# A change to a kernel

A Trainium2 kernel in Tile. Each change is traced through the code before it is run; then its result is given, and at the end why.

## The inputs

From the reference program:

~~~python
D_MODEL = 1024
BATCH = 1
SEQ = 1024
DEPTH = 2
DEC_BATCH = 8
DEC_SEQ = 1
PAST_LEN = 8192
PAGE_SIZE = 128
N_MIXERS = 2
EXPAND = 2
D_INNER = EXPAND * D_MODEL
A_EXPAND_RATIO = 128
A_HEADS = D_MODEL // A_EXPAND_RATIO
A_DK = A_EXPAND_RATIO
A_DV = D_INNER // A_HEADS
A_CHUNK = 64
B_CHUNK = 128
B_GROUPS = 8
B_DG = D_INNER // B_GROUPS
PLE_DIM = 256
N_A = (DEPTH + 1) // 2
N_B = DEPTH // 2
EPS = 1e-6
kernel_name = "hgrn2_chunkmlp_hybrid_step"
_drawn_inputs = setup_inputs
def setup_inputs(seed: int = 0) -> dict:
    key = jax.random.key(seed)
    ks = jax.random.split(key, 24)
    nrm = jax.random.normal
    f32 = jnp.float32
    return {
        "x_prompt": nrm(ks[0], (BATCH, SEQ, D_MODEL), f32),
        "x_sample": nrm(ks[1], (DEC_BATCH, DEC_SEQ, D_MODEL), f32),
        "state_hgrn": nrm(ks[2], (N_A, DEC_BATCH, A_HEADS, A_DK, A_DV), f32),
        "p_prompt": nrm(ks[3], (DEPTH, BATCH, SEQ, PLE_DIM), f32),
        "p_sample": nrm(ks[4], (DEPTH, DEC_BATCH, DEC_SEQ, PLE_DIM), f32),
        "norm_mix": 1.0 + 0.05 * nrm(ks[5], (DEPTH, D_MODEL), f32),
        "w_in_a": nrm(ks[6], (N_A, D_MODEL, 3 * D_INNER), f32) * D_MODEL ** -0.5,
        "lb_logits": nrm(ks[7], (N_A, A_HEADS * A_DK), f32),
        "gnorm_a": 1.0 + 0.05 * nrm(ks[8], (N_A, A_DV), f32),
        "w_out_a": nrm(ks[9], (N_A, D_INNER, D_MODEL), f32) * D_INNER ** -0.5,
        "w_in_b": nrm(ks[10], (N_B, D_MODEL, 3 * D_INNER), f32) * D_MODEL ** -0.5,
        "ln_v_g": 1.0 + 0.05 * nrm(ks[11], (N_B, D_INNER), f32),
        "ln_v_b": 0.02 * nrm(ks[12], (N_B, D_INNER), f32),
        "w_spatial": nrm(ks[13], (N_B, B_GROUPS, B_CHUNK, B_CHUNK), f32) * B_CHUNK ** -0.5,
        "b_spatial": 1.0 + 0.1 * nrm(ks[14], (N_B, B_GROUPS, B_CHUNK), f32),
        "w_out_b": nrm(ks[15], (N_B, D_INNER, D_MODEL), f32) * D_INNER ** -0.5,
        "norm_ple": 1.0 + 0.05 * nrm(ks[16], (DEPTH, D_MODEL), f32),
        "w_ple_gate": nrm(ks[17], (DEPTH, D_MODEL, D_MODEL), f32) * D_MODEL ** -0.5,
        "w_ple_proj": nrm(ks[18], (DEPTH, PLE_DIM, D_MODEL), f32) * PLE_DIM ** -0.5,
        "norm_final": 1.0 + 0.05 * nrm(ks[19], (D_MODEL,), f32),
    }
def setup_inputs(seed=0):
    import zlib
    import numpy as np
    out = dict(_drawn_inputs(seed))
    spreads = {}
    factors = {'ln_v_b': 2.907, 'norm_ple': 5.219}
    for name, (base, spread) in spreads.items():
        noise = np.random.default_rng([zlib.crc32(name.encode()), seed]).standard_normal(out[name].shape)
        drawn = base * np.exp(spread * noise) if base else spread * noise
        out[name] = __import__('jax').numpy.asarray(drawn.astype(out[name].dtype))
    for name, factor in factors.items():
        out[name] = (out[name] * factor).astype(out[name].dtype)
    return out
~~~

## The kernel

This version passes the check below. Parts that the changes do not touch are left out, as marked.

~~~python
import itertools
from contextlib import ExitStack
import concourse.bass as bass
import concourse.tile as tile
from concourse import mybir
from concourse._compat import with_exitstack
F32 = mybir.dt.float32
F32R = mybir.dt.float32r
I32 = mybir.dt.int32
U8 = mybir.dt.uint8
AF = mybir.ActivationFunctionType
ALU = mybir.AluOpType
PSUM = bass.MemoryType.PSUM
DRAM = bass.MemoryType.DRAM
P = 128
D = 1024
KT = D // P
SEQ = 1024
NS = 8
T = SEQ + NS
DI = 2048
MI = DI // P
NH = 8
DV = 256
PD = 256
EPS = 1e-6
CLAMP = 2.0 ** -26
# ... lines 28 to 33 stand in the diff
DL = 4
KB = 1
SDEL = ((6, 3), (6, 2), (4, 2))
NDEL = (((1, 2), (1, 3), (2, 2)), ((2, 2), (2, 4), (3, 3)))
OFF = (0, 384, 768)
W = (384, 384, 264)
NT = (3, 3, 2)
CH = (0, 1, 2)
class Ticks:
    def __init__(self):
        self.now = 0
        self.procs = []
    def spawn(self, gen, delay=0):
        self.procs.append([self.now + delay, None, gen])
    def tick(self):
        self.now += 1
        for p in list(self.procs):
            self._run(p)
    def _run(self, p):
        while p in self.procs and self.now >= p[0] and (p[1] is None or p[1]()):
# ... lines 54 to 65 left out
def trunk_kernel(ctx, tc, xT, st, pT, nrm, wina, lbl, gna, wouta, winb, lng, lnb, lngr, lnbr,
# ... lines 67 to 69 left out
    V, A, G, PE = nc.vector, nc.scalar, nc.gpsimd, nc.tensor
    ctx.enter_context(tc.manual_schedule(engines={mybir.EngineType.PE}))
    tk = Ticks()
    def pool(stack, name, bufs=1, **kw):
        return stack.enter_context(tc.tile_pool(name=name, bufs=bufs, reuse_waits="tile", **kw))
    cp = pool(ctx, "const")
    dram = ctx.enter_context(tc.tile_pool(name="dram", bufs=1, space=DRAM))
    wp = pool(ctx, "wts", 2)
    pp = pool(ctx, "psum", space=PSUM)
# ... lines 79 to 83 left out
    g32 = cp.tile([P, 5, KT], F32, name="g32")
    ozd = [dram.tile([P, MI, W[c]], F32, name=f"ozd{c}") for c in CH]
    ppd = [[dram.tile([P, T], F32, name=f"ppd{l}_{m}") for m in range(KT)] for l in range(2)]
    with ExitStack() as s:
        zp = pool(s, "warm")
        zps = pool(s, "warm_ps", space=PSUM)
        zf = zp.tile([P, 512], F32, name="zf")
        V.memset(zf, 0.0)
        zr = zp.tile([P, 512], F32R, name="zr")
        V.tensor_copy(zr, zf)
# ... lines 94 to 115 stand in the diff
    ws, nst = [None], [0]
    def split_weights(src, width, names, pl):
        hi = pl.tile([P, width], F32R, name=names[0], **names[2])
        lo = pl.tile([P, width], F32R, name=names[1], **names[2])
        A.copy(hi, src)
        V.tensor_tensor(lo, src, hi.bitcast(F32), ALU.subtract)
        return hi, lo
    PLAIN = ("whi", "wlo", {})
    SUMS = ("shi", "slo", dict(bufs=4))
    staged = {}
    def fetch_weights(n):
        src = wsrc[order[n][0]]
        for i in order[n][1:]:
            src = src[i]
        staged[n] = wp.tile([P, 1024], F32, name="wstg")
        nc.sync.dma_start(staged[n], src)
# ... lines 132 to 153 stand in the diff
        G.tensor_tensor(t, a21, a22, ALU.add)
        s1 = split_weights(t, 512, SUMS, ws[0])
        G.tensor_tensor(t, t, a11, ALU.subtract)
        s2 = split_weights(t, 512, SUMS, ws[0])
        t3 = ws[0].tile([P, 512], F32, name="ssum", bufs=2)
        G.tensor_tensor(t3, a11, a21, ALU.subtract)
        s3 = split_weights(t3, 512, SUMS, ws[0])
        G.tensor_tensor(t, a12, t, ALU.subtract)
        s4 = split_weights(t, 512, SUMS, ws[0])
        w1 = split_weights(a[1], 1024, PLAIN, wp)
        return w0, w1, (s1, s2, s3, s4)
    taken = [0]
    def take(*key):
        n = taken[0]
        assert order[n] == key, (order[n], key)
        load(n)
        load(n + 1, key[0] == "b")
        taken[0] += 1
        return loaded[n]
    last, rest = {}, {}
    def split(hi, lo, src, eng=V):
        last["split"] = A.copy(hi, src)
        last["lo"] = eng.tensor_tensor(lo, src, hi.bitcast(F32), ALU.subtract)
    def mm3(ps, wh, wl, xh, xl, first, last, more=False):
        PE.matmul(ps, wh, xh, start=first, stop=False, skip_group_check=more)
        PE.matmul(ps, wh, xl, start=False, stop=False, skip_group_check=more)
        PE.matmul(ps, wl, xh, start=False, stop=last, skip_group_check=more)
    def blk(t, j):
        return t[:, j * P:(j + 1) * P]
# ... lines 183 to 186 left out
    def drain(fill=None, per=0):
# ... lines 188 to 195 left out
    def accum_sq(sp, ssq, src, first, last, w, eng=G):
        if first:
            A.activation(ssq, src, AF.Square)
            return
        sq = sp.tile([P, 384], F32, name="sql", bufs=1) if last else sp.tile([P, 384], F32, name="tmp", bufs=4)
        if last:
            with tc.high_priority(offset=PRI):
                A.activation(sq[:, :w], src, AF.Square)
                if w == W[2]:
                    rest["sq"] = sq
                else:
                    V.tensor_tensor(ssq, ssq, sq[:, :w], ALU.add)
        else:
            A.activation(sq[:, :w], src, AF.Square)
            eng.tensor_tensor(ssq, ssq, sq[:, :w], ALU.add)
    def norm_sum(sp, ssq, c):
        cols = NT[c] + (c == 2)
        pss = pp.tile([P, 512], F32, name="pss", tag="po", bufs=1)
        parts = ssq if isinstance(ssq, list) else [ssq]
        if c == 2 and "sq" in rest:
            parts = parts + [rest.pop("sq")]
# ... lines 217 to 232 left out
        with tc.high_priority(offset=PRI):
# ... lines 234 to 238 left out
            t = sp.tile([P, 384], F32, name="tmp", bufs=4)
# ... lines 240 to 243 left out
    def proj(wt, xh, xl, c):
        wh, wl = wt
        ps = pp.tile([P, 512], F32, name="ps_proj", tag="mm", bufs=3)
        for k in range(KT):
            mm3(ps[:, :W[c]], blk(wh, k), blk(wl, k), xh[:, k, :], xl[:, k, :], k == 0, k == KT - 1)
            if k == 3:
                tk.tick()
        return ps
    def load_p(ap, l, c, ph, pl, behind=None, to=None):
        stg = ap.tile([P, 2, W[c]], F32, name=f"pstg{c}", bufs=1)
        nc.sync.dma_start(stg, pT[l][:, :, OFF[c]:OFF[c] + W[c]])
        ph[c], pl[c] = to or [ap.tile([P, 2, W[c]], F32R, name=f"p{x}{c}") for x in "hl"]
# ... lines 256 to 258 left out
    def places(stg):
        n = [0]
        def place(c, mm):
            pl_, tag, bufs = stg[n[0] % len(stg)]
            n[0] += 1
            return pl_.tile([P, 384], F32, name="pple_t", tag=tag, bufs=bufs)[:, :W[c]]
        return place
    def pple(l, ph, pl, half, place):
        wh, wl = take("p", l, half)
        for c in CH:
            for mm in range(4):
                ps = pp.tile([P, 512], F32, name="ps_pple", tag="mm", bufs=3)
                for k in range(2):
                    b = 2 * mm + k
                    mm3(ps[:, :W[c]], blk(wh, b), blk(wl, b), ph[c][:, k, :], pl[c][:, k, :], k == 0, k == 1)
                t = place(c, mm)
                with tc.high_priority(offset=PRI if l else 0):
                    last["pple"] = A.copy(t, ps[:, :W[c]])
                nc.sync.dma_start(ppd[l][4 * half + mm][:, OFF[c]:OFF[c] + W[c]], t)
                yield 1
    def load_split(hi, lo, src, stg):
# ... lines 280 to 302 stand in the diff
    def stage2(tp, bufs):
        return lambda w: tp.tile([P, 2, 384], F32, name="zstg", bufs=bufs)[:, :, :w]
    def one(tile):
        return lambda w: tile()[:, :w].rearrange("p (k t) -> p k t", k=1)
    def run(gen):
        for _ in gen:
            pass
    def out_half(ps, wt, zt, c, hf):
        for k in range(8):
# ... lines 312 to 318 stand in the diff
        return {(c, 0): (hh[c], hl[c], 8) for c in CH}
    def p_in_act(l, stage, load=True):
        fh, fl = (t.rearrange("p k t -> p (k t)")[:, :2 * T].rearrange("p (k t) -> p k t", k=2)
                  for t in (hh[2], hl[2]))
        for c in CH:
            o = slice(OFF[c], OFF[c] + W[c])
            for k in range(2 if load else 0):
                load_split(fh[:, k, o], fl[:, k, o], pT[l][:, k, o], stage(W[c]))
        return ([fh[:, :, OFF[c]:OFF[c] + W[c]] for c in CH], [fl[:, :, OFF[c]:OFF[c] + W[c]] for c in CH])
    ap = pool(ctx, "act")
    def new_act():
        return ([ap.tile([P, KT, W[c]], F32R, name=f"bh{c}") for c in CH],
                [ap.tile([P, KT, W[c]], F32R, name=f"bl{c}") for c in CH])
    sA = ExitStack()
    hh, hl = new_act()
    fq = pool(sA, "fkq")
    s0 = ExitStack()
    sp = pool(s0, "n0")
# ... lines 337 to 342 left out
    ph, pl = [None] * 3, [None] * 3
# ... lines 344 to 357 left out
    fill = pple(0, ph, pl, 0, places([(sp, "pple_t", 9)] * 9 + [(fq, "q", 3)] * 3))
    def first_norm(c):
# ... lines 360 to 362 left out
        eng = V if c == 0 else G
# ... lines 364 to 376 left out
        ps = proj(wt, hh[c], hl[c], c)
# ... lines 378 to 388 left out
        ps = proj(wt, hh[c], hl[c], c)
# ... lines 390 to 396 left out
        return dict(f=[], k=[], q=[], vh=[], vl=[], zs=[], dec={}, oz={})
# ... lines 398 to 400 left out
    for i, _ in enumerate(fill):
# ... lines 402 to 429 left out
    def head_proj(h, r):
        if h:
            wt = take("a", 8 + h)
            for c in CH:
                fk(h, r, wt, c)
            wt = take("a", h)
# ... lines 436 to 441 left out
        for c in CH:
            r["vh"].append(wa.tile([P, NT[c], DV], F32R, name=f"vh{c}"))
            r["vl"].append(wa.tile([P, NT[c], DV], F32R, name=f"vl{c}"))
# ... lines 445 to 447 left out
        for m in range(2):
            wt = take("a", 16 + 2 * h + m)
# ... lines 450 to 456 left out
        for c in CH:
            r["zs"].append(wa.tile([P, 2, W[c]], F32, name=f"zs{c}"))
# ... lines 459 to 486 left out
        lag = 2 + c
        gen = load_zt(zt, [(c, 0)], (stage2(wa, 2), one(lambda: fq.tile([P, 384], F32, name="f", bufs=3)))[c],
                      2 - c, lag, False)
        for _ in range(lag):
            next(gen)
        yield lambda: r.get(f"z{c}")
        for _ in gen:
            yield 1
    def v_token_major(h, r, m, c, vf):
        pt = pp.tile([P, 3, P], F32, name="pt_v", tag="pt", bufs=1)
# ... lines 497 to 507 left out
    def decay(h, r, c):
# ... lines 509 to 584 left out
        pt = pp.tile([P, 3, P], F32, name="pt_k", tag="mm", bufs=3)
# ... lines 586 to 596 left out
        with tc.high_priority(offset=PRI if last_head[0] else 0):
# ... lines 598 to 602 left out
        with tc.high_priority(offset=PRI):
            V.tensor_scalar(e, ss, DV * EPS, None, ALU.add)
        return rsqrt(wa, e, n)
    def out_transpose(on, tag="pt", bufs=1):
        pt = pp.tile([P, 2, P], F32, name="pt_o", tag=tag, bufs=bufs)
# ... lines 608 to 610 left out
    def recur(h, r):
        S = Sh = Sl = None
        for c in CH:
# ... lines 614 to 617 left out
            for i in range(NT[c]):
# ... lines 619 to 621 left out
                po = pp.tile([P, DV], F32, name="po", tag="po", bufs=1)
# ... lines 623 to 642 left out
    def finish(h, r, c, ss, ons):
# ... lines 644 to 649 left out
        oz = r["oz"][c] = wa.tile([P, 2, 384], F32, name="oz", bufs=2)
        for i in range(n):
            pt = out_transpose(ons[i])
# ... lines 653 to 660 left out
    def sample(h, r):
# ... lines 662 to 696 left out
        A.activation(on, on, AF.Copy, scale=y)
        yield OD[1]
        yield lambda: r.get("z2") and 2 in r["oz"]
        pt = out_transpose(on, "mm", 3)
        oz = r["oz"][2]
# ... lines 702 to 707 left out
    zt = {}
# ... lines 709 to 712 left out
    ph, pl = r["p"]
    pre = {}
    def last_fill():
        yield from pple(0, ph, pl, 1, places([(wa, t, 2 if t == "vf" else 1) for t in ("vf", "E", "R", "vf", "X", "Y")]))
        run(load_zt(zt, [(2, 0)], stage2(wa, 2), tie=False))
        assert not any(p[2].__name__ == "reload" for p in tk.procs)
        pre["w"] = take("oa", 0, 0)
        for c in (0, 1):
            pre[c] = pp.tile([P, 512], F32, name="ps_o", tag="mm", bufs=3)
            yield from out_half(pre[c], pre["w"], zt, c, 0)
    fill = last_fill()
    drain(fill, 1)
# ... lines 725 to 730 stand in the diff
        s = ExitStack()
        hp = pool(s, "h", side="right")
        rows = [[hp.tile([P, W[c]], F32, name=f"h{c}_{m}") for m in range(KT)] for c in CH]
        return s, rows, pool(s, "small", side="right")
# ... lines 735 to 803 stand in the diff
            pg = proj(wg, hh[c], hl[c], c)
            gt = sp.tile([P, 384], F32, name="tmp", bufs=4)
            with tc.high_priority(offset=PRI if m >= KT - 2 else 0):
                A.activation(gt[:, :w], pg[:, :w], AF.Sigmoid)
                V.tensor_tensor(gt[:, :w], gt[:, :w], pj[:, OFF[c]:OFF[c] + w], ALU.mult)
                V.tensor_tensor(hr[c][m], hr[c][m], gt[:, :w], ALU.add)
            accum_sq(sp, ssq[c], hr[c][m], m == 0, m == KT - 1, w)
            if l == 0:
                nc.sync.dma_start(hd[m][:, OFF[c]:OFF[c] + w], hr[c][m])
            tk.tick()
# ... lines 814 to 817 left out
        def pair(m):
            a, b = start(m), start(m + 1)
            for c in CH:
                group(m, c, *a)
                group(m + 1, c, *b)
                if m == KT - 2:
                    done(c)
        pair(0)
        for m in range(2, KT - 2):
            if m == 3 and mid:
                mid()
            a = start(m)
            for c in CH:
                group(m, c, *a)
        pair(KT - 2)
# ... lines 833 to 841 stand in the diff
            rs = norm_sum(sp, ssq[c], c)
        yield d[1]
        pbc = norm_bc(rs, c)
        w = W[c]
        with tc.high_priority(offset=PRI):
            for j in range(KT):
                t = hr[c][j]
# ... lines 849 to 857 stand in the diff
            with tc.issue_after(last["norm"].ins):
                V.tensor_tensor(b11, b12, b11, ALU.subtract)
                V.tensor_tensor(b12, b22, b12, ALU.subtract)
                V.tensor_tensor(b22, b22, b11, ALU.subtract)
                V.tensor_tensor(b21, b21, b22, ALU.subtract)
                for i, t in ((1, b22), (0, b11), (2, b12)):
                    split(xm[i][0][:, j, :], xm[i][1][:, j, :], t)
            yield 1
    with ExitStack() as sG:
        ep = pool(sG, "pj")
        ssq2 = new_ssq()
        hn = new_act()
        with ExitStack() as s:
            pq = pool(s, "p1", side="right")
            ph, pl = [None] * 3, [None] * 3
# ... lines 873 to 880 left out
    hh, hl = hn
    ws[0] = pool(sB, "wsum")
# ... lines 883 to 891 left out
    def vgroup(m, c, src, d=2):
        w = W[c]
        gv = wide()
        A.activation(gv[:, :w], src, AF.Gelu_apprx_tanh)
        if c == 2:
            G.tensor_copy(gvs[:, m, :], gv[:, 256:264])
        tk.spawn(vstore(m, c, gv), d)
    def vstore(m, c, gv):
        pt = pp.tile([P, 3, P], F32, name="pt_g", tag="pt", bufs=1)
# ... lines 901 to 927 left out
    wb2 = pool(sB, "workB2", side="right")
    wst = wb2.tile([P, 8, P], F32, name="wst")
    nc.sync.dma_start(wst, wsp)
    G.affine_select(wst, wst, [[0, 8], [1, P]], ALU.is_ge, 0.0, base=0, channel_multiplier=-1)
    bspb = wb2.tile([P, 8, P], F32, name="bspb")
    nc.sync.dma_start(bspb, bsp.partition_broadcast(P))
    w0 = wb2.tile([P, 8, 1], F32, name="w0")
    nc.sync.dma_start(w0, wsp[0, :, 0:1].partition_broadcast(P))
    rw = wb2.tile([P, 8, P], F32, name="rw")
    def row_sums():
        for g in range(8):
            pr = pp.tile([P, 512], F32, name="pr", tag="po", bufs=1)
            PE.matmul(pr[:, :P], ones, wst[:, g, :], start=True, stop=True)
# ... lines 941 to 1017 stand in the diff
    def layer_norm():
        for n in range(8):
            V.bn_aggr(mv[:, n, :], stats[:, n].rearrange("p m s -> p (m s)"))
        ve = wb.tile([P, 8], F32, name="ve")
        V.tensor_scalar(ve, mv[:, :, 1], EPS, None, ALU.add)
        ln["rstd"] = rsqrt(wb, ve, 8)
        sv = wb2.tile([P, MI, NS], F32, name="sv")
        sx = wb2.tile([P, MI, NS], F32, name="sx")
        s1 = wb.tile([P, NS], F32, name="s1")
        se = wb.tile([P, 8], F32, name="se")
        def reduce(src):
            V.tensor_reduce(s1, src.rearrange("p m b -> p b m"), mybir.AxisListType.X, ALU.add)
# ... lines 1030 to 1041 left out
        yield 3
        pr = total()
        sr_e = wb.tile([P, 8], F32, name="sr_e")
        V.tensor_scalar(sr_e, pr[:, :NS], 1.0 / DI, EPS, ALU.mult, ALU.add)
        srs = rsqrt(wb, sr_e, 8)
        bc = lambda col: col.rearrange("p (m o) -> p m o", o=1).broadcast_to([P, MI, NS])
        V.tensor_tensor(sx, sx, srs.rearrange("p (o b) -> p o b", o=1).broadcast_to([P, MI, NS]), ALU.mult)
        V.tensor_tensor(sx, sx, bc(lg[:, 0, :]), ALU.mult)
        V.tensor_tensor(sv, sx, bc(lg[:, 1, :]), ALU.add)
        nc.sync.dma_start(cv_s, sv)
        for g in range(8):
            V.tensor_scalar(ss_[:, 2 * g:2 * g + 2, :], sv[:, 2 * g:2 * g + 2, :], w0[:, g, 0:1],
# ... lines 1054 to 1060 stand in the diff
            V.scalar_tensor_tensor(bt, rw[:, g, :], lg[:, 1, 2 * g + mm:2 * g + mm + 1], bspb[:, g, :],
                                   ALU.mult, ALU.add)
            bts.append(bt)
        ss = {}
        def pre(mm, c):
            m = 2 * g + mm
            w, nt, n0 = W[c], NT[c], OFF[c] // P
            pss = p2[0].tile([P, 3, P], F32, name="psp", tag="p2", bufs=2)
            for i in range(nt):
                PE.matmul(pss[:, i, :], vn[:, n0 + i, mm * P:(mm + 1) * P], wst[:, g, :], start=True, stop=True)
            s = ss[mm, c] = wb2.tile([P, 384], F32, name="s", bufs=3)
            with tc.high_priority(offset=PRI):
                V.scalar_tensor_tensor(s[:, :nt * P].rearrange("p (n t) -> p n t", t=P), pss[:, :nt, :],
                                       lg[:, 0, m:m + 1],
                                       bts[mm].rearrange("p (o t) -> p o t", o=1).broadcast_to([P, nt, P]),
                                       ALU.mult, ALU.add)
            if c == 2:
                G.tensor_copy(s[:, 256:264], ln["s"][:, m, :])
            G.tensor_tensor(s[:, :w], s[:, :w], us[mm, c][:, :w], ALU.mult)
        def out(mm, c, src):
            w, s = W[c], ss[mm, c]
            sg = wb2.tile([P, 384], F32, name="sg", bufs=2)
            with tc.high_priority(offset=PRI if g == 7 else 0):
                A.activation(sg[:, :w], src, AF.Sigmoid)
# ... lines 1085 to 1091 stand in the diff
            A.activation(us[mm, c][:, :W[c]], src, AF.Gelu_apprx_tanh)
# ... lines 1093 to 1099 stand in the diff
            V.tensor_scalar(vn[:, n, :], vn[:, n, :], mv[:, n, 0:1], ln["rstd"][:, n:n + 1], ALU.subtract, ALU.mult)
        gb = wb2.tile([P, 2, DV], F32, name="gb", bufs=1)
        nc.sync.dma_start(gb[:, 0, :], lngr[g].partition_broadcast(P))
        nc.sync.dma_start(gb[:, 1, :], lnbr[g].partition_broadcast(P))
        cv = gb[:, 0, :]
        G.tensor_tensor(cv, vn[:, 7, :], cv, ALU.mult)
        G.tensor_tensor(cv, cv, gb[:, 1, :], ALU.add)
        nc.sync.dma_start(cv_p[:, g * DV:(g + 1) * DV], cv)
# ... lines 1108 to 1115 stand in the diff
                                    [t[:, 3 * i:3 * i + 3, :].rearrange("p a b -> p (a b)") for t in (rw, bspb)
                                     for i in range(2)] + [gb.rearrange("p a b -> p (a b)")[:, :384]])
            zq = load_zt(zt, [(1, 0), (0, 0), (1, 4)],
                         lambda w: next(zq_to)[:, :w].rearrange("p (k t) -> p k t", k=1),
                         1, ZQ, False)
            def fetch(n):
                return lambda: [next(zq, None) for _ in range(n)]
# ... lines 1123 to 1135 stand in the diff
        def final(c):
            yield FDEL[c][0]
            with tc.high_priority(offset=PRI):
                rs = norm_sum(sp, ssq4[c], c)
            yield FDEL[c][1]
            pbc = norm_bc(rs, c)
            w = W[c]
            for j in range(0, KT, 2):
                t = ep.tile([P, 2, 384], F32, name="yt", bufs=6)
                for i in range(2):
                    V.scalar_tensor_tensor(t[:, i, :w], hr[c][j + i], g32[:, 4, j + i:j + i + 1], pbc[:, :w],
# ... lines 1147 to 1151 left out
def kernel(**inputs):
# ... lines 1153 to 1167 left out
    pt = [fm(np.concatenate([i["p_prompt"][l].reshape(SEQ, PD), i["p_sample"][l].reshape(NS, PD)]))
# ... lines 1169 to 1180 left out
    arrays = dict(
        xT=fm(x),
        st=cc(i["state_hgrn"][0].transpose(1, 2, 0, 3)),
# ... lines 1184 to 1189 left out
        winb=wtiles(i["w_in_b"][0]),
# ... lines 1191 to 1206 left out
    for n, a in arrays.items():
        feed["in_" + n] = a
        args.append(nc.dram_tensor("in_" + n, a.shape, _mybir.dt.from_np(a.dtype), kind="ExternalInput").ap())
    for n, s in outs.items():
        args.append(nc.dram_tensor("out_" + n, s, _mybir.dt.float32, kind="ExternalOutput").ap())
# ... lines 1212 to 1221 left out
~~~

## The check

Each version is built for the chip and then run in the instruction-level simulator with its race detector on. The run must end, and the outputs must be finite and agree with the reference within bounds. A version can fail by a data race, a semaphore race, a deadlock, NaN or inf, wrong values, a read of memory that it has not written, or a refusal by the build. The simulator fills memory that was never written with NaN and refuses most reads of bytes that still belong to an earlier tile. Tile gives a tile its slot at its first write; tiles of one tag take their slots in the order in which the code first writes them, while other ready work may be reordered; a deadlock over slots is found when the kernel is built. The race detector takes semaphore waits and drains, with what follows from them, as order. Queue order serves between TensorE's matmuls and transposes, except in the row-tile case below; on another engine it does not order a compute instruction's write after an earlier compute instruction's read, whatever the distance. It also counts as data races, when nothing orders them, two engines on one PSUM bank and 32-partition quadrant, reads included; two matmuls from different row tiles of one tiling mode into one bank and quadrant; and two Pool instructions in which different Q7 cores both read or both write the same 16 partitions, the cores being counted from each operand's start partition. A wait on an engine's compute instruction covers its earlier compute instructions. Most reads of SBUF or PSUM bytes last written under another tensor's name are refused, padding included.

## Change 1, to the kernel above

~~~diff
--- before.py
+++ after.py
@@ -28,6 +28,7 @@
 PRI = 400
 NWARM = 12
 ZQ = 7
+ZR = 3
 FDEL = ((2, 2), (2, 2), (1, 3))
 SQD = (0, 6, 12)
 OD = (4, 4)
@@ -94,22 +95,22 @@
         zo = zps.tile([P, 512], F32, name="zo")
         for _ in range(NWARM):
             PE.matmul(zo, zr[:, :P], zr, start=True, stop=True)
+    def out_order(l):
+        return ([("o" + l, m, 0) for m in range(2)] + [("O" + l, m, 0) for m in range(2, KT, 2)] +
+                [("O" + l, m, 1) for m in range(0, KT - 2, 2)] + [("o" + l, m, 1) for m in range(KT - 2, KT)])
     order = [("p", 0, 0)]
     for h in range(NH):
         order += [("a", 8 + h), ("a", h), ("a", 16 + 2 * h), ("a", 17 + 2 * h),
                   ("a", 32 + 2 * h), ("a", 33 + 2 * h)]
     order += [("p", 0, 1)]
-    half_order = [(m, f) for q in range(0, KT, 2) for m, f in
-                  (((q, 0), (q + 1, 0), (q, 1), (q + 1, 1)) if q == 0 else
-                   ((q, 0), (q, 1), (q + 1, 0), (q + 1, 1)))]
-    order += [("oa", m, f) for m, f in half_order]
+    order += out_order("a")
     order += [("g", 0, m) for m in range(KT)]
     order += [("p", 1, 0)]
     order += [("b", MI + m) for m in range(4)] + [("B", MI + m) for m in range(4, MI, 2)]
     for g in range(8):
         order += [("B", 2 * g), ("B", 2 * MI + 2 * g)]
     order += [("p", 1, 1)]
-    order += [("ob", m, f) for m, f in half_order]
+    order += out_order("b")
     order += [("g", 1, m) for m in range(KT)]
     wsrc = {"p": wproj, "a": wina, "oa": wouta, "g": wgate, "b": winb, "ob": woutb}
     loaded = {}
@@ -132,22 +133,22 @@
     def load(n, wait=False):
         if n >= len(order) or n in loaded or wait and order[n][0] == "B":
             return
-        if order[n][0] == "B":
-            loaded[n] = load_unit(order[n][1])
+        if order[n][0][0].isupper():
+            loaded[n] = load_unit(*order[n])
             return
         if n not in staged:
             fetch_weights(n)
         stg = staged.pop(n)
         with tc.high_priority(offset=PRI if order[n][:2] == ("p", 1) or order[n][0] == "b" else 0):
             loaded[n] = split_weights(stg, 1024, PLAIN, wp)
-    def load_unit(m):
+    def load_unit(key, m, f=None):
         a = []
         for _ in range(2):
             a.append(ws[0].tile([P, 1024], F32, name="wstg3", bufs=1) if nst[0] % 3 == 2 else
                      wp.tile([P, 1024], F32, name="wstg"))
             nst[0] += 1
         for i in range(2):
-            nc.sync.dma_start(a[i], winb[m + i])
+            nc.sync.dma_start(a[i], winb[m + i] if f is None else wsrc[key.lower()][m + i, f])
         a11, a12, a21, a22 = (a[i][:, j * 512:(j + 1) * 512] for i in range(2) for j in range(2))
         w0 = split_weights(a[0], 1024, PLAIN, wp)
         t = ws[0].tile([P, 512], F32, name="ssum", bufs=2)
@@ -280,23 +281,24 @@
         nc.sync.dma_start(stg, src)
         split(hi, lo, stg)
     def load_zt(zt, parts, stage, n=2, lag=0, tie=True):
-        todo = [(c, k0, k) for c, k0 in parts for k in range(0, zt[c, k0][2], n)]
+        todo = [(ozd[c][:, k0 + k:k0 + k + n, :], *(x[:, k:k + n, :] for x in zt[c, k0][:2]), W[c])
+                for c, k0 in parts for k in range(0, zt[c, k0][2], n)]
+        return load_list(todo, stage, lag, tie)
+    def load_list(todo, stage, lag=0, tie=True, engines=(V,)):
         stg = []
         def fetch(i):
             if i < len(todo):
-                c, k0, k = todo[i]
-                stg.append(stage(W[c]))
-                last["zt"] = nc.sync.dma_start(stg[i], ozd[c][:, k0 + k:k0 + k + n, :])
+                stg.append(stage(todo[i][3]))
+                last["zt"] = nc.sync.dma_start(stg[i], todo[i][0])
         for i in range(len(todo) + lag):
             if not lag:
                 fetch(i)
             if i >= lag:
-                c, k0, k = todo[i - lag]
-                zh, zl, _ = zt[c, k0]
-                hi = A.copy(zh[:, k:k + n, :], stg[i - lag])
+                _, zh, zl, _ = todo[i - lag]
+                hi = A.copy(zh, stg[i - lag])
                 if tie:
                     tc.keep_in_program_order(hi)
-                V.tensor_tensor(zl[:, k:k + n, :], stg[i - lag], zh[:, k:k + n, :].bitcast(F32), ALU.subtract)
+                engines[i % len(engines)].tensor_tensor(zl, stg[i - lag], zh.bitcast(F32), ALU.subtract)
             if lag:
                 fetch(i)
             yield
@@ -312,7 +314,7 @@
             k0 = max(q for cc, q in zt if cc == c and q <= 8 * hf + k)
             zh, zl = (x[:, 8 * hf + k - k0, :] for x in zt[c, k0][:2])
             mm3(ps[:, :W[c]], blk(wt[0], k), blk(wt[1], k), zh, zl,
-                hf == 0 and k == 0, hf == 1 and k == 7)
+                k == 0, k == 7)
             if k % 4 == 3:
                 yield 2
     def new_zt():
@@ -725,6 +727,8 @@
     for _ in fill:
         pass
     sA.close()
+    tx = pool(ctx, "mix")
+    xm = [(tx.tile([P, 4, 384], F32R, name=f"xmh{i}"), tx.tile([P, 4, 384], F32R, name=f"xml{i}")) for i in range(3)]
     hd = [dram.tile([P, T], F32, name=f"hd{m}") for m in range(KT)]
     p2[0] = pool(ctx, "p2b", space=PSUM)
     def open_rows():
@@ -735,69 +739,194 @@
     sH, hr, sp = open_rows()
     def new_ssq():
         return [sp.tile([P, W[c]], F32, name=f"ssq{c}", bufs=1) for c in CH]
-    def out_phase(key, zt, ssq, first, done, pre, parts, late, fill=None):
+    def unit(wt, b, up, out, pre=None, early=False, then={}):
+        w0, w1, (s1, s2, s3, s4) = wt
+        half = lambda w, j: tuple(x[:, j * 512:(j + 1) * 512] for x in w)
+        a11, a12, a22 = half(w0, 0), half(w0, 1), half(w1, 1)
+        b11, b21, b22, t1, t2, t3, t4, (xh, xl) = (b[x] for x in ("b11", "b21", "b22", "t1", "t2", "t3", "t4", "c2"))
+        pre = pre or (lambda m, c: None)
+        def bank():
+            return pp.tile([P, 512], F32, name="ps_proj", tag="mm", bufs=3)
+        def prod(ps, w, x, more=False):
+            for k in range(4):
+                mm3(ps[:, :384], blk(w[0], k), blk(w[1], k), x[0][:, k, :], x[1][:, k, :], k == 0 and not more,
+                    k == 3, more)
+            tk.tick()
+        def last(m):
+            pre(m, 2)
+            out(m, 2, proj((w0, w1)[m], xh, xl, 2)[:, :W[2]])
+            tk.tick()
+        def after(i):
+            if i in then:
+                then[i]()
+        if early:
+            last(0)
+            last(1)
+            after(0)
+        ps1 = bank()
+        prod(ps1, a11, b11)
+        after(1)
+        u2 = up.tile([P, 384], F32, name="u2", bufs=2)
+        A.copy(u2, ps1[:, :384])
+        ps = bank()
+        prod(ps, s2, t2)
+        with tc.high_priority(offset=PRI):
+            V.tensor_tensor(u2, ps[:, :384], u2, ALU.add)
+        after(2)
+        pre(0, 0)
+        prod(ps1, a12, b21, True)
+        out(0, 0, ps1[:, :384])
+        after(3)
+        if not early:
+            last(0)
+        ps = bank()
+        prod(ps, s1, t1)
+        u4 = up.tile([P, 384], F32, name="u4", bufs=2)
+        with tc.high_priority(offset=PRI):
+            V.tensor_tensor(u4, ps[:, :384], u2, ALU.add)
+        after(4)
+        pre(1, 1)
+        psd_ = pp.tile([P, 384], F32, name="ps_d", tag="pA", bufs=1)
+        prod(psd_, s3, t3)
+        c22 = up.tile([P, 384], F32, name="c22", bufs=2)
+        with tc.high_priority(offset=PRI):
+            V.tensor_tensor(c22, psd_, u4, ALU.add)
+        out(1, 1, c22)
+        after(5)
+        pre(0, 1)
+        ps = bank()
+        prod(ps, s4, b22)
+        with tc.high_priority(offset=PRI):
+            V.tensor_tensor(u4, ps[:, :384], u4, ALU.add)
+        out(0, 1, u4)
+        after(6)
+        pre(1, 0)
+        prod(psd_, a22, t4, True)
+        with tc.high_priority(offset=PRI):
+            V.tensor_tensor(u2, psd_, u2, ALU.add)
+        out(1, 0, u2)
+        after(7)
+        if not early:
+            last(1)
+    def halves(c, *names):
+        return {n: tuple(x[:, 4 * j:4 * j + 4, :] for x in (hh[c], hl[c])) for j, n in enumerate(names)}
+    def mix_rows(b11, b12, b21, b22):
+        V.tensor_tensor(b11, b12, b11, ALU.subtract)
+        V.tensor_tensor(b12, b22, b12, ALU.subtract)
+        V.tensor_tensor(b22, b22, b11, ALU.subtract)
+        V.tensor_tensor(b21, b21, b22, ALU.subtract)
+    tdr = {}
+    def out_phase(key, b, ssq, first, done, pre, begin):
         with ExitStack() as s:
-            st = stage2(pool(s, "zstg"), 3)
-            zp = pool(s, "oz")
+            ws[0] = pool(s, "wsumo")
+            up = pool(s, "uo")
+            def raw():
+                return sp.tile([P, 384], F32, name="raw", tag="tmp", bufs=4)
+            def zr(w):
+                return up.tile([P, 384], F32, name="zr", bufs=ZR)[:, :w]
             def load_h(m):
-                if m < KT:
-                    src = xT[:, m] if first else hd[m]
-                    with tc.issue_after(last["zt"].ins):
-                        for c in CH:
-                            nc.sync.dma_start(hr[c][m], src[:, OFF[c]:OFF[c] + W[c]])
-            for c, k0, nk in parts:
-                zt[c, k0] = (zp.tile([P, nk, W[c]], F32R, name=f"zh{c}_{k0}"),
-                             zp.tile([P, nk, W[c]], F32R, name=f"zl{c}_{k0}"), nk)
-            if fill:
-                to = itertools.cycle([hr[c][m] for c in (2, 0) for m in range(4)])
-                more = load_zt(zt, late[0], one(lambda: next(to)), 1, 8)
-                todo = load_zt(zt, late[1], st, 2, 3)
-                for gen, n in ((more, 8), (todo, 3)):
-                    for _ in range(n):
-                        next(gen)
-                for _ in fill:
-                    tk.tick()
-                for _ in range(8):
-                    next(more)
-                run(todo)
-                run(more)
-            else:
-                run(load_zt(zt, late, st, tie=False))
-            for m in range(4):
-                load_h(m)
+                src = xT[:, m] if first else hd[m]
+                for c in CH:
+                    nc.sync.dma_start(hr[c][m], src[:, OFF[c]:OFF[c] + W[c]])
+            def quarters(k, rows):
+                for (c, o), t in zip(((0, 0), (1, 0), (0, 4), (1, 4)), rows):
+                    nc.sync.dma_start(t, ozd[c][:, k + o, :])
+            rows = [[raw() for _ in range(4)]] + [[hr[c][2 * j + i] for i in range(2) for c in (0, 1)] for j in (1, 2, 3)]
+            begin(up, rows, quarters, load_h)
+            def mix_first():
+                for j in range(4):
+                    mix_rows(*rows[j])
+                    for n, t in (("t2", rows[j][3]), ("t1", rows[j][0]), ("t3", rows[j][1])):
+                        split(b[n][0][:, j, :], b[n][1][:, j, :], t)
+                    yield 1
             def bank():
                 return pp.tile([P, 512], F32, name="ps_o", tag="mm", bufs=3)
-            def half(ps, wt, c, hf):
-                for _ in out_half(ps, wt, zt, c, hf):
+            def part(ps, wt, c, first, last):
+                for k in range(8):
+                    xh, xl = ([x[:, k] for x in b["c2"]] if c == 2 else
+                              [x[:, k % 4] for x in b[("b21" if k > 3 else "b11") if c == 0 else "b22" if k > 3 else "b12"]])
+                    mm3(ps[:, :W[c]], blk(wt[0], k), blk(wt[1], k), xh, xl, k == 0, k == 7)
+                    if k == 3:
+                        yield 1
+            def plain(ps, wt, c):
+                for _ in part(ps, wt, c, True, True):
                     tk.tick()
-            def add(m, c, ps):
-                with tc.high_priority(offset=PRI if m == KT - 1 else 0):
-                    V.tensor_tensor(hr[c][m], hr[c][m], ps[:, :W[c]], ALU.add)
-                accum_sq(sp, ssq[c], hr[c][m], m == 0, m == KT - 1, W[c])
-                if m == KT - 1:
-                    done(c)
+                tk.tick()
+                return ps
+            seen = set()
+            def add(m, c, src, end):
+                eng = V if src.space == PSUM else G
+                with tc.high_priority(offset=PRI if end and m >= KT - 2 else 0):
+                    eng.tensor_tensor(hr[c][m], hr[c][m], src[:, :W[c]], ALU.add)
+                if end:
+                    accum_sq(sp, ssq[c], hr[c][m], c not in seen, m == KT - 1, W[c])
+                    seen.add(c)
+                    if m == KT - 1:
+                        done(c)
+            tk.spawn(mix_first(), 1)
             wt = pre["w"] if pre else take(key, 0, 0)
             for c in CH:
                 if c not in pre:
-                    pre[c] = bank()
-                    half(pre[c], wt, c, 0)
+                    pre[c] = plain(bank(), wt, c)
+                add(0, c, pre[c], False)
             wt = take(key, 1, 0)
-            pre1 = [pp.tile([P, 384], F32, name="ps_o1", tag=t, bufs=1) for t in ("pA", "po", "pt")]
             for c in CH:
-                half(pre1[c], wt, c, 0)
-            for m, pm in ((0, pre), (1, pre1)):
-                wt = take(key, m, 1)
-                for c in CH:
-                    half(pm[c], wt, c, 1)
-                    add(m, c, pm[c])
-            for m in range(2, KT):
-                wts = [take(key, m, hf) for hf in range(2)]
-                load_h(m + 2)
-                for c in CH:
-                    ps = bank()
-                    for hf in range(2):
-                        half(ps, wts[hf], c, hf)
-                    add(m, c, ps)
+                add(1, c, plain(pp.tile([P, 384], F32, name="ps_o1", tag=("pA", "po", "pt")[c], bufs=1), wt, c), False)
+                if c == 1:
+                    while any(p[2].__name__ == "mix_first" for p in tk.procs):
+                        tk.tick()
+                    b["t4"] = b.pop("b12")
+                    for j in range(4):
+                        split(b["t4"][0][:, j, :], b["t4"][1][:, j, :], rows[j][2])
+                    for m in range(2, KT):
+                        load_h(m)
+            if not tdr:
+                for n in ("t1", "t2", "t3", "t4"):
+                    tdr[n] = dram.tile([P, 4, 384], F32, name="d" + n)
+            def mix_second():
+                for j in range(4):
+                    t = [raw() for _ in range(4)]
+                    quarters(8 + j, t)
+                    yield 3
+                    mix_rows(*t)
+                    for n, x in zip(("t1", "t3", "t4", "t2"), t):
+                        nc.sync.dma_start(tdr[n][:, j, :], x)
+                    yield 1
+            tk.spawn(mix_second(), 2)
+            def quarter(n, to=None):
+                src = {"b11": ozd[0][:, 8:12], "b21": ozd[0][:, 12:16], "b12": ozd[1][:, 8:12],
+                       "b22": ozd[1][:, 12:16]}.get(n)
+                src = tdr[n] if src is None else src
+                return [(src[:, k, :], b[to or n][0][:, k, :], b[to or n][1][:, k, :], 384) for k in range(4)]
+            def jobs():
+                todo = quarter("b11") + quarter("t2") + quarter("b21")
+                todo += [(ozd[2][:, 8 + k, :], b["c2"][0][:, k, :], b["c2"][1][:, k, :], W[2]) for k in range(8)]
+                todo += quarter("t1") + quarter("t3") + quarter("b22") + quarter("t4")
+                return load_list(todo, zr, ZR, False, (V, G))
+            def steps(gen, n):
+                return lambda: [next(gen, None) for _ in range(n)]
+            for f in range(2):
+                for m in range(2, KT, 2) if f == 0 else range(0, KT - 2, 2):
+                    wt = take(key.capitalize(), m, f)
+                    then = {}
+                    if (f, m) == (0, KT - 2):
+                        assert not any(p[2].__name__ == "mix_second" for p in tk.procs)
+                        gen = jobs()
+                        steps(gen, ZR)()
+                        then = {2: 4, 3: 4, 4: 4, 5: 8, 6: 4, 7: 4}
+                    elif (f, m) == (1, 0):
+                        then = {1: 4, 2: 4}
+                    elif (f, m) == (1, KT - 4):
+                        gen = load_list(quarter("b12", "t1"), zr, 4, False, (V, G))
+                        steps(gen, 4)()
+                        then = {4: 4}
+                    unit(wt, b, up, lambda i, c, src: add(m + i, c, src, f == 1), early=(f, m) == (0, KT - 2),
+                         then={i: steps(gen, n) for i, n in then.items()})
+            b["b12"] = b["t1"]
+            wts = [take(key, m, 1) for m in (KT - 2, KT - 1)]
+            for c in CH:
+                for m, wt in zip((KT - 2, KT - 1), wts):
+                    add(m, c, plain(bank(), wt, c), True)
     def ple(l, ep, hh, hl, ssq, done, mid=None):
         def group(m, c, wg, pj):
             w = W[c]
@@ -833,9 +962,22 @@
     def norm_spawn(c, ssq, gi, act, d):
         tk.spawn(norm_proc(sp, ssq[c], lambda j: hr[c][j], gi, act[0][c], act[1][c], c, d[c]))
     ssq = new_ssq()
-    act = new_act()
-    out_phase("oa", zt, ssq, True, lambda c: norm_spawn(c, ssq, 1, act, NDEL[0]), pre,
-              [(c, 8, 8) for c in CH], [(c, 8) for c in CH])
+    acts = []
+    def norm_next(ssq, gi, d):
+        def done(c):
+            if not c:
+                acts.append(new_act())
+            norm_spawn(c, ssq, gi, acts[-1], d)
+        return done
+    def begin(up, rows, quarters, load_h):
+        for j in range(4):
+            quarters(j, rows[j])
+            if j < 2:
+                load_h(j)
+    out_phase("oa", dict(halves(0, "b11", "b21"), **halves(1, "b12", "b22"), c2=(hh[2], hl[2]),
+                         **{f"t{i + 1}": x for i, x in enumerate(xm)}),
+              ssq, True, norm_next(ssq, 1, NDEL[0]), pre, begin)
+    act = acts[-1]
     def norm_rows(c, ssq, gi, out, d):
         yield d[0]
         with tc.high_priority(offset=PRI):
@@ -849,9 +991,7 @@
                 V.scalar_tensor_tensor(t, t, g32[:, gi, j:j + 1], pbc[:, :w], ALU.mult, ALU.mult)
                 split(out[0][c][:, j, :], out[1][c][:, j, :], t, V if j % 2 else G)
         last["norm"] = last["lo"]
-    tx = pool(ctx, "mix")
     sB = ExitStack()
-    xm = [(tx.tile([P, 4, 384], F32R, name=f"xmh{i}"), tx.tile([P, 4, 384], F32R, name=f"xml{i}")) for i in range(3)]
     def mix():
         for j in range(4):
             b11, b12, b21, b22 = hr[0][j], hr[1][j], hr[0][j + 4], hr[1][j + 4]
@@ -941,77 +1081,10 @@
             V.tensor_copy(rw[:, g, :], pr[:, :P])
             yield 3
     tk.spawn(row_sums(), 20)
-    def unit(wt, out, pre=None, early=False, then=()):
-        w0, w1, (s1, s2, s3, s4) = wt
-        half = lambda w, j: tuple(x[:, j * 512:(j + 1) * 512] for x in w)
-        a11, a12, a22 = half(w0, 0), half(w0, 1), half(w1, 1)
-        side = lambda c, j: (hh[c][:, 4 * j:4 * j + 4, :], hl[c][:, 4 * j:4 * j + 4, :])
-        b11, b21, t4, b22 = side(0, 0), side(0, 1), side(1, 0), side(1, 1)
-        t1, t2, t3 = xm
-        pre = pre or (lambda m, c: None)
-        def bank():
-            return pp.tile([P, 512], F32, name="ps_proj", tag="mm", bufs=3)
-        def prod(ps, w, x, more=False):
-            for k in range(4):
-                mm3(ps[:, :384], blk(w[0], k), blk(w[1], k), x[0][:, k, :], x[1][:, k, :], k == 0 and not more,
-                    k == 3, more)
-            tk.tick()
-        def last(m):
-            pre(m, 2)
-            out(m, 2, proj((w0, w1)[m], hh[2], hl[2], 2)[:, :W[2]])
-            tk.tick()
-        def after(i):
-            if i < len(then) and then[i]:
-                then[i]()
-        if early:
-            last(0)
-            last(1)
-            after(0)
-        ps1 = bank()
-        prod(ps1, a11, b11)
-        u2 = wb2.tile([P, 384], F32, name="u2", bufs=2)
-        A.copy(u2, ps1[:, :384])
-        ps = bank()
-        prod(ps, s2, t2)
-        with tc.high_priority(offset=PRI):
-            V.tensor_tensor(u2, ps[:, :384], u2, ALU.add)
-        after(2)
-        pre(0, 0)
-        prod(ps1, a12, b21, True)
-        out(0, 0, ps1[:, :384])
-        after(3)
-        if not early:
-            last(0)
-        ps = bank()
-        prod(ps, s1, t1)
-        u4 = wb2.tile([P, 384], F32, name="u4", bufs=2)
-        with tc.high_priority(offset=PRI):
-            V.tensor_tensor(u4, ps[:, :384], u2, ALU.add)
-        after(4)
-        pre(1, 1)
-        psd_ = pp.tile([P, 384], F32, name="ps_d", tag="pA", bufs=1)
-        prod(psd_, s3, t3)
-        c22 = wb2.tile([P, 384], F32, name="c22", bufs=2)
-        with tc.high_priority(offset=PRI):
-            V.tensor_tensor(c22, psd_, u4, ALU.add)
-        out(1, 1, c22)
-        after(5)
-        pre(0, 1)
-        ps = bank()
-        prod(ps, s4, b22)
-        with tc.high_priority(offset=PRI):
-            V.tensor_tensor(u4, ps[:, :384], u4, ALU.add)
-        out(0, 1, u4)
-        pre(1, 0)
-        prod(psd_, a22, t4, True)
-        with tc.high_priority(offset=PRI):
-            V.tensor_tensor(u2, psd_, u2, ALU.add)
-        out(1, 0, u2)
-        after(7)
-        if not early:
-            last(1)
+    wide_b = dict(halves(0, "b11", "b21"), **halves(1, "t4", "b22"), c2=(hh[2], hl[2]),
+                  **{f"t{i + 1}": x for i, x in enumerate(xm)})
     for m in range(4, MI, 2):
-        unit(take("B", MI + m), lambda i, c, src: vgroup(m + i, c, src), early=m == 4)
+        unit(take("B", MI + m), wide_b, wb2, lambda i, c, src: vgroup(m + i, c, src), early=m == 4)
     mv = wb.tile([P, 8, 2], F32, name="mv")
     ss_ = wb2.tile([P, MI, NS], F32, name="ss_")
     ln = {}
@@ -1054,7 +1127,7 @@
                             bspb[:, g, 0:1], ALU.mult, ALU.add)
         ln["s"] = ss_
     tk.spawn(layer_norm(), 4)
-    def spatial(g, vn, us, wt, then=()):
+    def spatial(g, vn, us, wt, then={}):
         bts = []
         for mm in range(2):
             bt = wb2.tile([P, P], F32, name="bt", bufs=2)
@@ -1085,7 +1158,7 @@
                 V.tensor_tensor(sg[:, :w], sg[:, :w], src, ALU.mult)
                 V.tensor_tensor(s[:, :w], s[:, :w], sg[:, :w], ALU.mult)
             nc.sync.dma_start(ozd[c][:, 2 * g + mm, :], s[:, :w])
-        unit(wt, out, pre, bool(then), then)
+        unit(wt, wide_b, wb2, out, pre, bool(then), then)
     def gated(us):
         def out(mm, c, src):
             us[mm, c] = wide()
@@ -1093,7 +1166,7 @@
         return out
     for g in range(8):
         us = {}
-        unit(take("B", 2 * g), gated(us))
+        unit(take("B", 2 * g), wide_b, wb2, gated(us))
         vn = wb2.tile([P, 8, DV], F32, name="vn", bufs=1)
         nc.sync.dma_start(vn, vraw[g])
         for n in range(8):
@@ -1108,8 +1181,7 @@
         if g < 7:
             spatial(g, vn, us, take("B", 2 * MI + 2 * g))
         else:
-            zt = {(0, 0): (hh[0], hl[0], 8), (1, 0): (*xm[1], 4), (1, 4): (*xm[0], 4), (1, 8): (*xm[2], 4),
-                  (0, 8): (hh[1], hl[1], 8), (2, 8): (hh[2], hl[2], 8)}
+            zt = {(0, 0): (hh[0], hl[0], 8), (1, 0): (*xm[1], 4), (1, 4): (*xm[0], 4), (2, 0): (hh[2], hl[2], 8)}
             ph, pl = p_in_act(1, None, False)
             free = ws[0].tile([P, 1024], F32, name="wstg3", bufs=1)
             zq_to = itertools.cycle([free[:, 384 * i:384 * i + 384] for i in range(2)] +
@@ -1123,13 +1195,29 @@
             def first():
                 fetch(ZQ)()
                 p_in_act(1, lambda w: ws[0].tile([P, 512], F32, name="ssum", bufs=2)[:, :w])
-            spatial(g, vn, us, take("B", 2 * MI + 2 * g), (first, None, fetch(4), fetch(8), fetch(4)))
+            spatial(g, vn, us, take("B", 2 * MI + 2 * g), {0: first, 2: fetch(4), 3: fetch(8), 4: fetch(4)})
     sB.close()
     sH, hr, sp = open_rows()
     ssq3 = new_ssq()
-    act3 = new_act()
-    out_phase("ob", zt, ssq3, False, lambda c: norm_spawn(c, ssq3, 3, act3, NDEL[0]), {},
-              [(1, 12, 4), (2, 0, 8)], [[(2, 0), (2, 8)], [(0, 8), (1, 8), (1, 12)]], pple(1, ph, pl, 1, lambda c, mm: hr[c][4 + mm]))
+    def begin(up, rows, quarters, load_h):
+        tags = [("u2", 2), ("u4", 2), ("c22", 2)]
+        place = itertools.cycle([t for t, n in tags for _ in range(n)])
+        def to(c, mm):
+            t = next(place)
+            return up.tile([P, 384], F32, name="pple_t", tag=t, bufs=dict(tags)[t])[:, :W[c]]
+        more = load_zt(zt, [(2, 0)], lambda w: up.tile([P, 384], F32, name="zr", bufs=ZR)[:, :w].rearrange("p (k t) -> p k t", k=1), 1, ZR)
+        for _ in range(ZR):
+            next(more)
+        for j in range(4):
+            quarters(j, rows[j])
+            if j < 2:
+                load_h(j)
+        for _ in pple(1, ph, pl, 1, to):
+            tk.tick()
+        run(more)
+    out_phase("ob", dict(halves(0, "b11", "b21"), **halves(1, "t1", "t2"), c2=(hh[2], hl[2]), b12=xm[1], b22=xm[0], t3=xm[2]),
+              ssq3, False, norm_next(ssq3, 3, NDEL[0]), {}, begin)
+    act3 = acts[-1]
     with ExitStack() as sE:
         ep = pool(sE, "end")
         ssq4 = new_ssq()
~~~

### Trace

**Step 1. The hunks.**
- `ZR = 3`: new constant, the depth of staging tag "zr".
- `out_order(l)`: two plain entries, units for m=2,4,6 of half 0, units for m=0,2,4 of half 1, and two plain entries.
- `load` and `load_unit(key, m, f)`: uppercase keys take the unit path, with source `wsrc[key.lower()][m + i, f]`.
- `load_zt` is split into itself and `load_list`, which can alternate V and G.
- `out_half`: start and stop now sit inside one half.
- Pool "mix" (six tiles of [P,4,384]) opens earlier.
- `unit` takes `b`, `up` and a dict `then`. `mix_rows` is new and `out_phase` is rewritten (pools "wsumo" and "uo", tags "tmp", "mm", "pA", "po", "pt", DRAM `tdr`).
- `acts`/`norm_next` delay `new_act`. Both `begin` functions, `wide_b` and the calls follow.

**Step 2. Weight order.** Do the takes match? `pre["w"]` takes ("oa",0,0), then ("oa",1,0). `key.capitalize()` gives "Oa" with (2,0), (4,0), (6,0), (0,1), (2,1), (4,1), then come "oa" (6,1) and (7,1). That equals `out_order`. The first "Oa" load is triggered by `take(key, 1, 0)`, after `ws[0] = pool(s, "wsumo")`. Key "B" passes f=None and keeps `winb[m + i]`. The 512-wide blocks are k 0-3 and k 4-7, matching the row blocks of `b`.

**Step 3. Algebra.** `mix_rows` makes b11 := b12−b11 (T1), b12 := b22−b12 (T3), b22 := b22−T1 (T2) and b21 := b21−T2 (the sign `a22·t4` needs). `mix_first` stores row 3 as t2, row 0 as t1 and row 1 as t3; row 2 is stored as t4 later, at `c == 1` of m=1. `mix_second` zips ("t1","t3","t4","t2") with the same positions. `quarters` supplies (c0,k), (c1,k), (c0,k+4), (c1,k+4), which are b11, b12, b21, b22. Consistent.

**Step 4. First half, operand lifetimes.** For "oa", b12 is the front of `hh[1]` and t1..t3 are `xm`. t4 replaces b12 only when `c == 1` of m=1 has been emitted; m=0 c=1 was in `pre[1]`, and c=2 reads `c2`. For "ob", b12=`xm[1]`, b22=`xm[0]`, t3=`xm[2]`, and t1/t2 are the halves of `hh[1]`, whose unit readers are finished. `zt` there loads (1,0) into `xm[1]` and (1,4) into `xm[0]`. The raw rows of j=1..3 lie in `hr[0..1][2..7]`; `load_h(2..7)` follows the t4 splits, while m=0,1 were loaded in `begin`. No byte is needed twice.

**Step 5. `hh[2]` in "ob".** Does the sample block overwrite the layer's p input too early? `more` does three fetch-only steps (lag 3), then `for _ in pple(1, ph, pl, 1, to)` emits every read of p, and only `run(more)` writes `hh[2]`, all eight k. Tile orders the write after those reads. The p outputs use tags u2, u4, c22 with the same bufs=2 and the same shape as the unit's tiles.

**Step 6. Refill at the half change.** In `jobs` the list is b11 4, t2 4, b21 4, c2 8, t1 4, t3 4, b22 4, t4 4, which is 36 items. Three steps only fetch. In unit (0,6), early runs both `last` first, so c2 is free. After(2) converts b11, after(3) t2, after(4) b21, after(5) all of c2, after(6) t1, after(7) t3: 28 items, each behind its last product. In unit (1,0), after(1) converts b22 and after(2) t4, both before `prod(ps, s4, b22)` and `prod(psd_, a22, t4, True)`. Steps total 3+28+8 = 39 = 36+3. Exact.

**Step 7. `tdr` ready?** `mix_second` starts two ticks later and each j takes 4, so it ends near tick 18. A unit ticks 7 times in `prod` and 4 times around its `last` calls, 11 in all, so units m=2 and m=4 give 22 before the assert at m=6. All four rows of `tdr` are written before `jobs` emits reads, and DRAM tiles are tracked.

**Step 8. Lag 4 with three "zr" slots.** `load_list(quarter("b12", "t1"), zr, 4, ...)` then `steps(gen, 4)()` emits four fetches while `bufs=ZR` is 3. Does the fourth lock? It waits for the release of tile 0, whose readers are the copy and subtract emitted at after(4). Those wait only for DMA 0 and the PE product `prod(ps, s1, t1)`; neither depends on fetch 3. No later "zr" tile is needed by them. Other ready work may be scheduled past a waiting first write, so the cycle does not form. Its cost is only delay.

**Step 9. Last plain rows and `new_act`.** `b["b12"] = b["t1"]` now holds half 1 of b12, with t1's last product already emitted. At c=0, m=7, `done(0)` allocates new acts; slots are taken at first write. The spawned norm writes bh0 while later reads are of `hh[1]` or `xm` and `hh[2]`; bh1 follows c=1 likewise. No tile waits on a reader behind itself.

`wts` takes both (6,1) and (7,1), which also emits the load of ("g",·,0) into the third whi turn. That load waits on (6,1)'s PE reads, which need nothing from it.

**Step 10. "tmp" slots.** `rows[0]` takes all four, and `rows[0][2]` holds its slot until the t4 splits. `add(..., False)` allocates none, and `mix_second` and `accum_sq` follow. No holder waits on a later allocator.

**Step 11. Accumulation and engines.** In `add`, PSUM sources go to V and SBUF sources to G, which respects GPSIMD having no PSUM access, as the Trainium skill's PSUM page states. Sources u4, c22, u2 are SBUF; ps1, proj and the plain banks are PSUM. Whether a slice carries `.space` is not shown by printed lines. Every m gets exactly one add per half: 0,1 plain and 2..7 units, then 0..5 units and 6,7 plain. `seen` makes the first square a write per c, and m=7 closes each c last. `out_half` with start k==0 and stop k==7 gives one closed group per bank.

**Step 12. Space.** "wsumo": shi/slo 16 KiB, ssum 4, wstg3 4, giving 24. "uo": 9 + 4.5 = 13.5. Sum 37.5. For "oa" add "mix" 36, total 73.5. Removed there: zstg 9 and oz 2·(12+12+8.25) = 64.5, total 73.5. For "ob", removed: 9 + 12 + 16.5 = 37.5. Both balance to the byte.

**Step 13. Remaining users.** `spatial` passes `unit(wt, wide_b, wb2, out, pre, bool(then), then)`, and the dict {0,2,3,4} reproduces the old tuple's places. `load_zt` slices `zt` at the call; the printed calls have the entries set, while `reload`'s head is left out.

**Step 14. Weighing.** No fault was found. The riskiest access is the overwriting of t1 in unit (1,4), with four fetches over three slots; it is closed by `then = {4: 4}`, which stands behind `prod(ps, s1, t1)`. Residual doubt lies in `.space` on slices and in scheduler details. A pass is the forecast.

Verdict before the run: it passes the check (chance of passing: 77 in 100).

### Result

The version passed the check.

## Why change 1 passed

A near version read memory that it had not written, or went out of bounds:

~~~text
RuntimeError: Attempt to read data for sbuf tensor ssq1_10192 (id: 1512) accessed memory that's potentially conflicting with
  - zs0_9297 (line 460, id: 1352)
~~~

From that version to this one:

~~~diff
--- before.py
+++ after.py
@@ -854,4 +854,5 @@
                 tk.tick()
                 return ps
+            seen = set()
             def add(m, c, src, end):
                 eng = V if src.space == PSUM else G
@@ -859,5 +860,6 @@
                     eng.tensor_tensor(hr[c][m], hr[c][m], src[:, :W[c]], ALU.add)
                 if end:
-                    accum_sq(sp, ssq[c], hr[c][m], m == 0, m == KT - 1, W[c])
+                    accum_sq(sp, ssq[c], hr[c][m], c not in seen, m == KT - 1, W[c])
+                    seen.add(c)
                     if m == KT - 1:
                         done(c)
~~~

The easiest place to break is the first write of the per-chunk square sums `ssq[c]`. In `accum_sq`, only `first` makes `A.activation(ssq, src, AF.Square)` a plain write. Every other call adds into `ssq`, and so reads it, except the last row of chunk 2, whose square is set aside in `rest["sq"]`.

Before the change each `m` came in order, so `m == 0` was first for every chunk. Now the second half begins with `unit` on rows 0 and 1, which calls `out(0, 0, ...)`, then `last(0)`, then `out(1, 1, c22)`, and only later `out(0, 1, u4)`. Chunks 0 and 2 therefore start at m=0, but chunk 1 starts at m=1.

`c not in seen` with `seen.add(c)` follows the actual order and makes m=1 the write for chunk 1.

The near version kept `m == 0`. Its m=1 call added into `ssq1` before any write, and the message names exactly `ssq1`, whose bytes still belonged to `zs0`. That the read came in the "oa" phase is likely. Had it run on, m=0 would have overwritten m=1's square (not run).

The deciding rule is the stated check: most reads of bytes that still belong to an earlier tile are refused, this add's read of `ssq1` among them. The order comes from the code.

On a chip. No chip run of this version is shown, and a pass in the simulator leaves that open.

The trace in hindsight. Step 11 touched the deciding line, "`seen` makes the first square a write per c", and that is true. It did not run the second half's order, so it did not show that chunk 1 meets m=1 before m=0, the one reason the line is needed. Step 14 ranked the overwriting of t1, with four fetches over three "zr" slots, as riskiest instead.

The recounts hold: 36 items plus lag 3 gives 39 steps, two units give 22 ticks, and the pools balance at 73.5 and 37.5 KiB.

The pass settles for the checker the doubts over `.space` on slices and over four fetches on three slots. Step 8's "only delay" was not timed. Step 7 rested partly on the left-out lines of `_run`.

To carry over. When a change reorders the producers of a running sum, list per accumulator which call arrives first, and check that the initialising flag follows that order and not a fixed index such as `m == 0`.
